# A change to a kernel

A Trainium2 kernel in raw Bass. Each change is traced through the code before it is run; then its result is given, and at the end why.

## The inputs

From the reference program:

~~~python
D_MODEL = 2048
BATCH = 1
SEQ = 256
DEPTH = 2
DEC_BATCH = 8
DEC_SEQ = 1
PAST_LEN = 2048
PAGE_SIZE = 128
MIX_WIDTH = D_MODEL
N_MEM = 256
MEM_HEADS = 4
MEM_HEAD_DIM = 128
MEM_WIDTH = MEM_HEADS * MEM_HEAD_DIM
TOK_WIDTH = MIX_WIDTH - MEM_WIDTH
FOX_HEAD_DIM = 128
FOX_HEADS = TOK_WIDTH // FOX_HEAD_DIM
RWKV_HEAD_DIM = 64
RWKV_HEADS = TOK_WIDTH // RWKV_HEAD_DIM
DECAY_LORA = 96
ICLR_LORA = 96
SHIFT_DIM = 3 * TOK_WIDTH + DECAY_LORA + ICLR_LORA
FOX_IN = 3 * TOK_WIDTH + FOX_HEADS + MEM_WIDTH + MIX_WIDTH
RWKV_IN = SHIFT_DIM + MEM_WIDTH + MIX_WIDTH
FOX_SPLITS = (TOK_WIDTH, 2 * TOK_WIDTH, 3 * TOK_WIDTH, 3 * TOK_WIDTH + FOX_HEADS, 3 * TOK_WIDTH + FOX_HEADS + MEM_WIDTH)
RWKV_SPLITS = (SHIFT_DIM, SHIFT_DIM + MEM_WIDTH)
SHIFT_SPLITS = (TOK_WIDTH, 2 * TOK_WIDTH, 3 * TOK_WIDTH, 3 * TOK_WIDTH + DECAY_LORA)
N_FOX_LAYERS = (DEPTH + 1) // 2
N_RWKV_LAYERS = DEPTH // 2
Q_BLOCK = 128
RMS_EPS = 1e-6
GN_EPS = 64e-5
NEG_INF = -1e30
~~~

The reference program's inputs, by name, type and shape:

~~~text
x_prompt: float32 [1, 256, 2048]
x_sample: float32 [8, 1, 2048]
cache_fox_k: float32 [1, 160, 128, 12, 128]
cache_fox_v: float32 [1, 160, 128, 12, 128]
cache_fox_logf: float32 [1, 160, 128, 12]
cache_mem_k: float32 [2, 8, 256, 4, 128]
cache_mem_v: float32 [2, 8, 256, 4, 128]
state_rwkv_wkv: float32 [1, 8, 24, 64, 64]
state_rwkv_shift: float32 [1, 8, 1, 4800]
page_table: int32 [8, 16]
mem_prompt: float32 [1, 256, 2048]
g_pre: float32 [2, 2048]
g_post: float32 [2, 2048]
g_mem: float32 [2, 2048]
w_mem: float32 [2, 2048, 1024]
w_o: float32 [2, 2048, 2048]
fox_w_in: float32 [1, 2048, 7180]
fox_b_f: float32 [1, 12]
rwkv_w_in: float32 [1, 2048, 7360]
rwkv_mu: float32 [1, 4800]
rwkv_w0: float32 [1, 1536]
rwkv_w_w2: float32 [1, 96, 1536]
rwkv_a0: float32 [1, 1536]
rwkv_w_a2: float32 [1, 96, 1536]
rwkv_k_k: float32 [1, 1536]
rwkv_k_a: float32 [1, 1536]
rwkv_r_k: float32 [1, 1536]
rwkv_ln_w: float32 [1, 1536]
rwkv_ln_b: float32 [1, 1536]
~~~

## The kernel

This version passes the check below. Parts that the changes do not touch are left out, as marked.

~~~python
from contextlib import ExitStack
import numpy as np
import concourse.bass as bass
from concourse import mybir
F32 = mybir.dt.float32
I32 = mybir.dt.int32
ALU = mybir.AluOpType
ACT = mybir.ActivationFunctionType
AX = mybir.AxisListType
P = 128
D = 2048
KT = D // P
NPR = 256
NS = 8
T = NPR + NS
# ... lines 16 to 24 left out
U = 256
# ... lines 26 to 33 left out
AR = 11930
# ... lines 35 to 70 left out
UNITS = [("wq", n, "q", 2 * n) for n in range(6)] + [("wqm0", n, "qm", 2 * n) for n in range(2)]
# ... lines 72 to 76 left out
    for name, unit, kind in (("wkv", 2 * n, "k"), ("wkv", 2 * n + 1, "v")):
# ... lines 78 to 99 left out
M_WO0 = 2 * len(UNITS)
UNITS += [("wo0", n, "wo", 2 * n) for n in range(8)]
M_OF = {(u[2], u[3] + t): 2 * n + t for n, u in enumerate(UNITS) for t in range(2)}
M_LORA, M_QM1, M_RKV, M_G1, M_WO1 = 88, 90, 94, 130, 146
# ... lines 104 to 109 stand in the diff
NPG = [NS if x == MS else PAGES for x in STREAMS]
KST = [sum(NPG[:n]) for n in range(N_STREAMS + 1)]
NK = KST[-1]
V_OVER = NK - KRING
K_FILLS, V_FILLS = NK // KRING, NK // VRING
# ... lines 115 to 125 left out
CST = [sum(NCH[:n]) for n in range(N_STREAMS + 1)]
# ... lines 127 to 157 left out
        for part in [(*x, n) for n in range(4)] if x[0] == "unit" else [x]:
# ... lines 159 to 162 left out
def trunk_step(nc, I, O):
    ctx = ExitStack()
    with ctx:
        def sb(name, shape, dt=F32):
            return ctx.enter_context(nc.sbuf_tensor(name, shape, dt))
        sems = {}
        def sem(name):
            if name not in sems:
                sems[name] = ctx.enter_context(nc.semaphore(name))
            return sems[name]
        xT = sb("xT", [P, KT, T])
        qT = xT
        hT = sb("hT", [P, KT, T])
        oT = sb("oT", [P, KT, T])
        gT = sb("gT", [P, KT, T])
        wring = sb("wring", [P, 2, KT * U])
# ... lines 179 to 189 left out
        arena = sb("arena", [P, AR])
# ... lines 191 to 203 left out
        psum = ctx.enter_context(nc.psum_tensor("psum", [P, 8, 512], F32))
# ... lines 205 to 226 left out
        S = r0.take(2, PAGES * FH)
# ... lines 228 to 263 left out
        sq0 = re.take(2, T)
        acc0, accg, accx, accxx, prx, inv2 = (re.take(T) for _ in range(6))
# ... lines 266 to 304 left out
        sq1, acc1 = sx[:, 0:2, :], sx[:, 2, :]
# ... lines 306 to 322 left out
        rw1 = Region(wring[:, :, :].rearrange("p a n -> p (a n)"), 2 * KT * U)
# ... lines 324 to 327 left out
        kpg = wring[:, :, :].rearrange("p a n -> p (a n)").rearrange("p (r n) -> p r n", r=NS)
        rl = Region(arena[:, late_at:late_at + 2048], 2048)
        qb1 = rl.take(3, MH * P)
        ov1 = rl.take(4 * P)
        rl2 = Region(arena[:, late2_at:late2_at + 2 * T], 2 * T)
        SM1 = rl2.take(2, 32)
        PM1 = rl2.take(96)
        mx1, dg1, ps1 = (rl2.take(32) for _ in range(3))
# ... lines 336 to 341 stand in the diff
        gpre = lambda l: gvec[:, 0, l, :]
        gpost = lambda l: gvec[:, 1, l, :]
        gmem = lambda l: gvec[:, 2, l, :]
        memv = gflat[:, 0:KT * NMEM].rearrange("p (k t) -> p k t", k=KT)
        memv0 = oT[:, :, 0:NMEM]
# ... lines 347 to 351 left out
            def do(self, ins):
                self.n += 1
                ins.then_inc(self.s, 1)
                self.eng.wait_ge(self.s, val(self.i, self.per, self.n))
# ... lines 356 to 361 left out
        near = nc.dram_tensor("near", (4, 8, BLK * BLK), F32, kind="Internal").ap()
        solvedU = nc.dram_tensor("solved_u", (4, 8, BLK * BLK), F32, kind="Internal").ap()
        solvedT = nc.dram_tensor("solved_t", (4, 8, BLK * BLK), F32, kind="Internal").ap()
        vcols = nc.dram_tensor("vcols", (2, NS, 64), F32, kind="Internal").ap()
        block = ctx.enter_context(nc.Block())
        @block.sync
        def _(sp):
            sp.dma_start(gvec[:, :, :, :].rearrange("p a l k -> p (a l k)"), I["gvec"]).then_inc(sem("vec_in"), 16)
            for c in range(4):
                sp.dma_start(xT[:, 4 * c:4 * c + 4, :], I["xT"][:, 4 * c:4 * c + 4, :]).then_inc(sem(f"x_quarter{c}"), 16)
                part = slice(4 * c * U, (4 * c + 4) * U)
                sp.dma_start(wring[:, 0, part], I["wq"][0][:, part]).then_inc(sem(f"w_quarter{c}"), 16)
            sp.dma_start(cst[:, :], I["consts"]).then_inc(sem("const_in"), 16)
            def unit(arr, index, slot, full="w_full"):
                dst = wring[:, slot, :]
                if isinstance(index, int):
                    src = arr[index]
                else:
# ... lines 380 to 385 stand in the diff
                    unit(I[name], index, u % 2, "w0_full")
                if u == 1:
                    sp.dma_start(gflat[:, 0:KT * NMEM], I["memT"].rearrange("p k t -> p (k t)")).then_inc(sem("mem_in"), 16)
                    sp.dma_start(bf[:, :], I["bf"]).then_inc(sem("vec_in2"), 16)
                    sp.dma_start(muL[:, :], I["muL"]).then_inc(sem("vec_in2"), 16)
                    sp.dma_start(lnv[:, :, :].rearrange("p a b -> p (a b)"), I["lnv"]).then_inc(sem("vec_in2"), 16)
                    sp.dma_start(shL[:, :, :], I["shL"]).then_inc(sem("vec_in2"), 16)
                if (kind, first) == ("wo", 2):
                    sp.wait_ge(sem("u_out"), 1)
# ... lines 395 to 397 left out
                    sp.dma_start(xT[:, :, :], I["xT"]).then_inc(sem("x_in2"), 16)
            sp.wait_ge(sem("p_done"), M_LORA - 2)
            for n in range(2):
                sp.dma_start(wring[:, 0, n * KT * LORA:(n + 1) * KT * LORA], I["wl"][n]).then_inc(sem("w_full0"), 16)
            sp.wait_ge(sem("p_done"), M_LORA)
            unit(I["wqm1"], 0, 1)
            def pair(index, name, dst, full):
# ... lines 405 to 409 left out
            sp.wait_ge(sem("p_done"), M_LORA + 2)
# ... lines 411 to 414 left out
            sp.wait_ge(sem("p_done"), M_QM1 + 4)
            sp.dma_start(masks, I["masks"]).then_inc(sem("masks_in"), 16)
# ... lines 417 to 429 left out
            def late_unit(v):
                sp.wait_ge(sem("p_done"), M_G1 - 3 if v == 0 else M_G1 if v < 3 else M_G1 + 2 * (v - 3) + 2)
                sp.dma_start(gunit[:, v % 3, :], I["wg1"][v] if v < 8 else I["wo1"][v - 8]).then_inc(sem(f"u_full{v % 3}"), 16)
# ... lines 433 to 444 left out
                    sp.wait_ge(sem("p_done"), M_RKV + 3 * (o + 2))
# ... lines 446 to 474 left out
            pool.wait_ge(sem("p_done"), 2)
# ... lines 476 to 492 left out
                    pool.wait_ge(sem("v_used"), n - VRING + 1)
# ... lines 494 to 502 left out
        def _(pe):
            mm = nc.tensor.matmul
            def tile(m, rhs, n):
# ... lines 506 to 510 left out
                if bank < 2:
                    pe.wait_ge(sem("p_free"), m + 1)
                for k in range(KT):
                    last = mm(psum[:, bank, 0:n], w[:, k, t * P:(t + 1) * P], rhs[:, k, 0:n], start=(k == 0), stop=(k == KT - 1))
                last.then_inc(sem("p_done"), 1)
            def half_tile(m, half, rhs, n):
                u, t, slot = m // 2, m % 2, m // 2 % 2
                if half == 0:
                    if t == 0:
                        pe.wait_ge(sem(f"w0_full{slot}"), 16 * (u // 2 + u % 2))
                    pe.wait_ge(sem("p_free"), m + 1)
# ... lines 522 to 524 left out
                if half:
                    last.then_inc(sem("p_done"), 1)
            def first_tiles():
                for c in range(4):
                    pe.wait_ge(sem(f"w_quarter{c}"), 16)
                    pe.wait_ge(sem("h_out"), c + 1)
                    for t in range(2):
# ... lines 532 to 534 left out
                        if c == 3:
                            last.then_inc(sem("p_done"), 1)
            def lora_tiles(after):
                pe.wait_ge(sem("w_full0"), 32)
                for t in range(2):
                    pe.wait_ge(sem("p_free"), M_LORA + t + 1)
                for k in range(KT):
                    if k % 4 == 0:
                        pe.wait_ge(sem("h_out"), after + k // 4 + 1)
                    for t in range(2):
                        m = M_LORA + t
                        w = wring[:, 0, t * KT * LORA:(t + 1) * KT * LORA].rearrange("p (k n) -> p k n", k=KT)
                        last = mm(psum[0:LORA, m % 2, 0:T], w[:, k, :], hT[:, k, :], start=(k == 0), stop=(k == KT - 1))
                        if k == KT - 1:
                            last.then_inc(sem("p_done"), 1)
            def memory_queries():
                for t in range(4):
# ... lines 552 to 554 left out
                    w = wring[:, slot, :].rearrange("p (k n) -> p k n", k=KT)
                    pe.wait_ge(sem("p_free"), m + 1)
                    for k in range(KT):
                        last = mm(psum[:, m % 2, 0:T], w[:, k, t % 2 * P:(t % 2 + 1) * P], hT[:, k, :], start=(k == 0), stop=(k == KT - 1))
                    last.then_inc(sem("p_done"), 1)
            def late_half(m, half):
                v, t = (m - M_G1) // 2, m % 2
                if half == 0:
                    if t == 0:
                        pe.wait_ge(sem(f"u_full{v % 3}"), 16 * (v // 3 + 1))
# ... lines 565 to 576 stand in the diff
                        pe.wait_ge(sem("n_sq"), k // 4 + 1)
                    last = mm(A[:, 0:n], ones, buf[:, k, 0:n], start=(k == 0), stop=(k == KT - 1))
                last.then_inc(sem("n_ss"), 1)
            def scores(o, keys, queries, causal):
# ... lines 581 to 623 left out
            def memory_rows(layer, h):
                pe.wait_ge(sem("p_free"), M_OF[f"m{layer}", MH + h] + 1 + 2)
                pe.wait_ge(sem(B_FREE["mr", layer, h][0]), B_FREE["mr", layer, h][1])
# ... lines 627 to 629 left out
            def value_rows(n):
                pe.wait_ge(sem("p_free"), M_OF["v", 2 * n + 1] + 1 + 2)
# ... lines 632 to 643 left out
            def step(name, *at):
                if name == "unit":
                    _, _, kind, first = UNITS[at[0]]
# ... lines 647 to 665 left out
                            pe.wait_ge(sem("p_free"), M_OF["m0", 3] + 1 + 2)
# ... lines 667 to 669 left out
                        pe.wait_ge(sem("p_free"), M_OF["k", h // 2 * 2 + 1] + 1 + 2)
                        scores(at[0], kvp[:, h % 2, 0:NPR], qT[:, h, 0:NPR], True)
                elif name == "T":
                    pe.wait_ge(sem(B_FREE["T", at[0]][0]), B_FREE["T", at[0]][1])
# ... lines 674 to 683 left out
            def spread_queries(n, c):
                x, nth = STREAMS[n], CST[n] + c
                pe.wait_ge(sem("qb_c"), nth)
                if nth < 2:
                    pe.wait_ge(sem("p_free"), M_OF["q", 4 * c + 3] + 1 + 2)
# ... lines 689 to 691 left out
                    pe.wait_ge(sem("p_free"), M_OF["qm", 3] + 1 + 2)
# ... lines 693 to 735 left out
                last.then_inc(sem("v_used"), 1)
# ... lines 737 to 742 left out
            def late_step(name, n):
                if name == "q":
                    nth = CST[-1] + n
# ... lines 746 to 761 left out
                elif name == "values":
# ... lines 763 to 772 left out
                    last.then_inc(sem("v_used"), 1)
# ... lines 774 to 778 left out
            for u in range(6):
                if u == 0:
# ... lines 781 to 783 left out
                    mm(A[:, 0:T], ones, oT[:, 4, 0:T], start=True, stop=True).then_inc(sem("n_ss"), 1)
# ... lines 785 to 805 left out
            pe.wait_ge(sem("p_free"), M_OF["q", 11] + 1 + 2)
            spread_queries(0, 2)
            for slot in range(SLOTS):
                done = V_ENDS.get(slot)
                if done is not None:
                    turn_outputs(*done)
                steps = SLOT_STEPS[slot]
                if done is not None and steps and steps[0][0] == "unit":
# ... lines 814 to 824 left out
                        denominators(n)
                for x in steps:
                    step(*x)
                for x in SPREAD_AT.get(slot, ()):
# ... lines 829 to 836 stand in the diff
            lora_tiles(8)
            memory_queries()
            def turn_of(o):
                fill, prepare, solve, late = (0 <= n < RP for n in (o + 2, o + 1, o, o - 1))
                b, a = o % 2, (o + 1) % 2
                w = runit[:, b, :].rearrange("p (k n) -> p k n", k=KT)
                def project_part(n):
                    if (o, n) in EARLY_AT:
                        late_half(M_G1 + EARLY_AT[o, n] // 2, EARLY_AT[o, n] % 2)
# ... lines 846 to 850 left out
                    if n % 4 == 0:
                        pe.wait_ge(sem("p_free"), m + 1)
# ... lines 853 to 857 left out
                    if n % 4 == 3:
                        last.then_inc(sem("p_done"), 1)
# ... lines 860 to 915 left out
                def level_d(n):
# ... lines 917 to 925 left out
                    for q in range(4):
                        x, at0, W = X[:, q // 2, :], (q % 2) * 256, Wsb[:, q * P:(q + 1) * P]
                        if n == 0:
                            U = TU16[:, q, P:2 * P]
# ... lines 930 to 986 left out
                if not prepare and fill:
                    heads = {0: "S0", 2: "T0 S1", 3: "O0", 4: "T1 S2", 5: "O1", 6: "T2 S3", 7: "O2", 8: "T3", 9: "O3"}
                    for n in range(12):
                        project_part(n)
                        for x in heads.get(n, "").split():
                            h = int(x[1])
                            nth = MH + FH + h
                            if x == "S0":
                                pe.wait_ge(sem("p_free"), M_QM1 + 4 + 2)
# ... lines 996 to 1041 left out
            pe.wait_ge(sem("lr_out"), 1)
            for o in range(-2, RP + 1):
                turn_of(o)
            for n in range(EARLY, 32):
# ... lines 1046 to 1053 stand in the diff
        def _(act):
            ac = nc.scalar.activation
            act.dma_start(wfb, I["wf"]).then_inc(sem("wf_in"), 16)
            act.sem_inc(sem("p_free"), 2)
            def tile_out(i, per, m, dst, n, func=ACT.Copy, scale=1.0, width=P, then=None):
                act.wait_ge(sem("p_done"), val(i, per, m + 1))
                ac(dst, psum[0:width, m % 2, 0:n], func, scale=scale).then_inc(sem("p_free"), 1)
            def dyn(buf, i, k):
                return buf[:, bass.ds(i + k, 1), :].rearrange("p a t -> p (a t)")
# ... lines 1063 to 1075 stand in the diff
                    act.wait_ge(sem("stored_mem"), 32)
                    act.wait_ge(sem("mr_t"), MH)
                act.wait_ge(sem("p_done"), m + 1)
                ac(kmT[:, n, :] if n < MH else mvT[:, n - MH, :], psum[:, m % 2, 0:NMEM], ACT.Copy).then_inc(sem("p_free"), 1)
                if n == 2 * MH - 1:
                    act.wait_ge(sem("p_free"), m + 1 + 2)
                    act.dma_start(O["mk"][layer], kmT[:, :, :].rearrange("p h t -> p (h t)")).then_inc(sem("stored_mem"), 16)
                    act.dma_start(O["mv"][layer], mvT.rearrange("p h t -> p (h t)")).then_inc(sem("stored_mem"), 16)
            def kv_tile(kind, m, n):
                j = n % 2
                if kind == "k" and j == 0:
# ... lines 1087 to 1089 left out
                b = 2 * (kind == "v") + j
                act.wait_ge(sem("p_done"), m + 1)
                ac(kvp[:, b, :], psum[:, m % 2, 0:T], ACT.Copy)
                ac((kS, vS)[kind == "v"][:, n, :], psum[:, m % 2, NPR:T], ACT.Copy).then_inc(sem("p_free"), 1)
                if j == 1:
                    act.wait_ge(sem("p_free"), m + 1 + 2)
# ... lines 1096 to 1104 left out
            def turned(o, causal, PTw):
                act.wait_ge(sem("at_t"), o + 1)
                act.wait_ge(sem("at_y"), o)
                if causal:
                    ac(PTw[:, 0, :], B[:, 0:NPR], ACT.Copy)
                    ac(PTw[:, 1, P:NPR], B[:, NPR + P:2 * NPR], ACT.Copy).then_inc(sem("at_pt"), 1)
                else:
                    ac(PTw[:, :, :].rearrange("p a t -> p (a t)"), B[:, :], ACT.Copy).then_inc(sem("at_pt"), 1)
            def weighed(o, dst):
                act.wait_ge(sem("at_y"), o + 1)
                ac(dst, Y[:, 0:NPR], ACT.Copy).then_inc(sem("at_o"), 1)
            def step(name, *at):
                if name == "unit":
                    _, _, kind, first = UNITS[at[0]]
                    for t in (at[1] // 2,) if at[1] % 2 else ():
# ... lines 1120 to 1124 left out
                        elif kind == "g":
                            if n == 0:
                                act.wait_ge(sem("p_done"), M_MEM1 + 1)
# ... lines 1128 to 1130 left out
                elif name == "f" and at[0] == 0:
                    act.wait_ge(sem("f_vec"), 1)
                    ac(ftmp, ftmp, ACT.Exp, scale=-1.0).then_inc(sem("f_act"), 1)
# ... lines 1134 to 1143 left out
                elif name == "mr":
                    layer, h = at
# ... lines 1146 to 1159 left out
            def queries_out(n, c):
                x, nth = STREAMS[n], CST[n] + c
# ... lines 1162 to 1172 left out
                    act.wait_ge(sem("v_used"), KST[n - 1])
# ... lines 1174 to 1180 left out
                act.wait_ge(sem("v_used"), KST[n] + (4 * part + 4 if mem else PAGES))
# ... lines 1182 to 1192 left out
            def late_step(name, n):
                if name == "q":
                    act.wait_ge(sem("qb_t"), CST[-1] + n + 1)
                    if n >= 3:
                        act.wait_ge(sem("k_used"), NK + n - 2)
                    ac(qb1[:, n % 3, :], Wp, ACT.Copy).then_inc(sem("qb_c"), 1)
# ... lines 1199 to 1201 left out
                elif name == "values":
                    act.wait_ge(sem("v_used"), NK + n + 1)
                    if n:
                        act.wait_ge(sem("ov_t"), OV_TURNS + n)
                    ac(ov1, Vp, ACT.Copy).then_inc(sem("ov_c"), 1)
                elif name == "out":
                    act.wait_ge(sem("ov_t"), OV_TURNS + n + 1)
                    src = Vp.rearrange("p (m c) -> p m c", m=4)[:, :, 0:100:33]
                    ac(o11[:, 4 * n:4 * n + 4, :], src, ACT.Copy).then_inc(sem("ov_c"), 1)
# ... lines 1211 to 1217 left out
            for u in range(6):
# ... lines 1219 to 1226 left out
                if u == 4:
                    queries_out(0, 1)
                    for nth, c in enumerate((1, 2, 0)):
                        act.wait_ge(sem("d_t"), nth + 1)
                        ac(DS.rearrange("p (n h) -> p h n", h=FH)[:, 4 * c:4 * c + 4, :],
                           (Wp, Xp, Vp)[c].rearrange("p (h n) -> p h n", h=4), ACT.Copy).then_inc(sem("lf_d"), 1)
            queries_out(0, 2)
            nth = 0
            for slot in range(SLOTS + 1):
                if slot in V_ENDS:
                    outputs_turned(*V_ENDS[slot], nth)
                    nth += 1
# ... lines 1239 to 1248 left out
                    queries_out(*x)
                if slot == MERGE_AT:
                    act.wait_ge(sem("mg_in"), 1)
                    ac(e1, e1, ACT.Exp)
# ... lines 1253 to 1259 stand in the diff
                act.wait_ge(sem("x_new"), c + 1)
                for k in range(4 * c, 4 * c + 4):
                    last = ac(hT[:, k, :], xT[:, k, :], ACT.Copy, scale=gpre(1)[:, k:k + 1])
                last.then_inc(sem("h_out"), 1)
# ... lines 1264 to 1269 left out
            ac(wlT[0:LORA, 1, :], sx[0:LORA, 1, :], ACT.Copy).then_inc(sem("lr_out"), 1)
            def turn_of(o):
# ... lines 1272 to 1279 left out
                def projected(t):
# ... lines 1281 to 1292 left out
                    act.wait_ge(sem("p_done"), m + 1)
                    ac(pb[:, t, 1:T + 1], psum[:, m % 2, 0:T], ACT.Copy)
                    ac(shout[:, 3 * (o + 2) + t, :], psum[:, m % 2, NPR - 1:T], ACT.Copy)
                    ac(pm[:, t, :], psum[:, m % 2, 0:T], ACT.Copy, scale=om[:, b, t:t + 1]).then_inc(sem("p_free"), 1)
                def level(n):
                    if solve:
                        act.wait_ge(sem("lv_w"), 3 * o + n + 1)
                        if n < 2:
                            ac(Wsb, Wp, ACT.Copy).then_inc(sem("ws_out"), 1)
                        else:
                            ac(Wsb[64:P, 0:256], Wp[64:P, 0:256], ACT.Copy).then_inc(sem("ws_out"), 1)
# ... lines 1304 to 1308 left out
                def right_side(c):
                    if solve:
                        act.wait_ge(sem("c_y"), 2 * o + c + 1)
                        ac(CT, (Y, Wp)[c][:, 0:P], ACT.Copy, scale=-1.0).then_inc(sem("ct_out"), 1)
                def right_turned(c):
                    if solve:
                        act.wait_ge(sem("c_t"), 2 * o + c + 1)
                        ac(Cn, Vp[:, c * 256:c * 256 + P], ACT.Copy).then_inc(sem("c_out"), 1)
# ... lines 1317 to 1324 left out
                if not prepare and fill:
                    own_share()
                    for x in "E0 T0 E1 p0 W0 T1 E2 W1 T2 E3 p1 W2 T3 W3 p2".split():
                        n = int(x[1])
                        nth = MH + FH + n
# ... lines 1330 to 1349 left out
                if prepare:
# ... lines 1351 to 1355 left out
                    ac(lw[:, NPR:T], lw[:, NPR:T], ACT.Exp, scale=-EXPM).then_inc(sem("ex_out"), 1)
# ... lines 1357 to 1371 left out
                if prepare:
                    act.wait_ge(sem("nm_zero"), 1)
                    act.wait_ge(sem("gm_out"), 4 * (o + 2))
                    for n in range(2):
# ... lines 1376 to 1378 left out
                        for s in range(0, P, 2 * m):
                            last = ac(NM[s:s + m, n, :, s + m:s + 2 * m], GM[s:s + m, a, :, s + m:s + 2 * m], ACT.Copy)
# ... lines 1381 to 1392 left out
            for n in range(EARLY, 32):
                if n % 2:
                    tile_out(None, 1, M_G1 + n // 2, gT[:, n // 2, :], T, func=ACT.Silu)
                if n in LATE:
# ... lines 1397 to 1403 stand in the diff
                act.dma_start(O["yT"][:, 4 * c * T:(4 * c + 4) * T], xT[:, 4 * c:4 * c + 4, :].rearrange("p k t -> p (k t)"))\
                    .then_inc(sem("stored_y"), 16)
            act.wait_ge(sem("stored_y"), 64)
            act.wait_ge(sem("stored_lf"), 16)
# ... lines 1408 to 1412 left out
        def _(dve):
            v_ = nc.vector
            tt, ts, stt = v_.tensor_tensor, v_.tensor_scalar, v_.scalar_tensor_tensor
# ... lines 1416 to 1420 left out
            def inverse_root(o, n, buf):
                dve.wait_ge(sem("n_ss"), o + 1)
                ts(buf[:, 0:n], A[:, 0:n], 1.0 / D, RMS_EPS, ALU.mult, ALU.add).then_inc(sem("n_ms"), 1)
# ... lines 1424 to 1429 left out
            def largest_score(o, causal, nm_):
# ... lines 1431 to 1442 left out
                ts(nm_, mxk, -1.0, None, ALU.mult).then_inc(sem("at_m"), 1)
# ... lines 1444 to 1450 left out
            def step(name, *at):
                if name == "f" and at[0] == 0:
# ... lines 1453 to 1459 left out
                    tt(fpT, fpT, ftmp, ALU.subtract).then_inc(sem("f_vec"), 1)
# ... lines 1461 to 1478 left out
                    dve.wait_ge(sem("p_free"), M_OF["v", FH - 1] + 1 + 2)
# ... lines 1480 to 1488 left out
                    dve.wait_ge(sem("p_free"), M_OF["g", 4 * c + 3] + 1 + 2)
# ... lines 1490 to 1542 left out
            def less_largest(n):
# ... lines 1544 to 1549 left out
                s3 = S[:, n % 2, :].rearrange("p (g h) -> p g h", h=FH)
# ... lines 1551 to 1564 left out
            def merge():
# ... lines 1566 to 1570 left out
                tt(e2, selfS, mall, ALU.subtract).then_inc(sem("mg_in"), 1)
# ... lines 1572 to 1586 left out
            def memory_samples():
# ... lines 1588 to 1598 left out
                dve.wait_ge(sem("k_used"), NK + NS)
# ... lines 1600 to 1602 left out
                ts(dg1[0:32, :], ident[0:32, 0:32], m121[0:32, 0:1], None, ALU.mult).then_inc(sem("sm_dg"), 1)
                dve.wait_ge(sem("sm_mb"), n + 1)
                tt(SM1, SM1, A[:, 256:288].unsqueeze(1).to_broadcast([P, 2, 32]), ALU.subtract).then_inc(sem("sm_sub"), 1)
                dve.wait_ge(sem("sm_e"), n + 1)
                v_.tensor_reduce(ps1, PM1[:, 0:64].rearrange("p (t c) -> p c t", t=2), AX.X, ALU.add).then_inc(sem("sm_ps"), 1)
# ... lines 1608 to 1610 left out
                ch.do(tt(oT[:, FH:KT, NPR:T], o11.rearrange("p m h -> p h m"), rden1.rearrange("p m h -> p h m"), ALU.mult))
            def gated(c):
                rows4 = slice(4 * c, 4 * c + 4)
                dve.wait_ge(sem("p_free"), M_G1 + 4 * c + 4 + 2)
                split = min(max(EARLY // 2, rows4.start), rows4.stop)
                for src, a, b in ((sg, rows4.start, split), (gT, split, rows4.stop)):
# ... lines 1617 to 1656 stand in the diff
            def residual(c, buf):
                rows4 = slice(4 * c, 4 * c + 4)
                ch.do(tt(oT[:, rows4, :], oT[:, rows4, :], buf.unsqueeze(1).to_broadcast([P, 4, T]), ALU.mult))
                return tt(xT[:, rows4, :], xT[:, rows4, :], oT[:, rows4, :], ALU.add)
            quad, total = oT[:, 0:4, :], oT[:, 4:8, :]
            for c in range(4):
                dve.wait_ge(sem(f"x_quarter{c}"), 16)
                x4 = xT[:, 4 * c:4 * c + 4, :]
                if c == 0:
                    ch.do(tt(total, x4, x4, ALU.mult))
                else:
                    ch.do(tt(quad, x4, x4, ALU.mult))
                    ch.do(tt(total, total, quad, ALU.add))
            ch.do(tt(total[:, 0:2, :], total[:, 0:2, :], total[:, 2:4, :], ALU.add))
            tt(total[:, 0, :], total[:, 0, :], total[:, 1, :], ALU.add).then_inc(sem("n_acc"), 1)
            inverse_root(0, T, rs)
            def queries_normed(n):
                m = M_OF["q", n]
                dve.wait_ge(sem("p_done"), m + 1)
                stt(qT[:, n, :], psum[:, m + 4 if 2 <= m < 4 else m % 2, 0:T], SCALE, rs, ALU.mult, ALU.mult).then_inc(sem("p_free"), 1)
# ... lines 1677 to 1695 left out
            tt(Fs, Fs, lfT, ALU.subtract).then_inc(sem("lf_fs"), 1)
# ... lines 1697 to 1706 left out
            dve.wait_ge(sem("p_done"), 12)
# ... lines 1708 to 1712 left out
            for slot in range(SLOTS):
                if FIRST <= slot < NK:
# ... lines 1715 to 1725 left out
                        largest(n)
                for x in SLOT_STEPS[slot]:
                    step(*x)
                if slot == MERGE_AT:
# ... lines 1730 to 1738 stand in the diff
            dve.wait_ge(sem("n_ms"), 3)
            dve.wait_ge(sem("n_ss"), 6)
            ch.do(tt(prx, inv2, B[:, 0:T], ALU.mult))
            ch.do(tt(prx, prx, Xp[:, 0:T], ALU.add))
# ... lines 1743 to 1746 left out
            ch.do(stt(prx, accx, 2.0, prx, ALU.mult, ALU.add))
            ch.do(ts(prx, prx, 0.0, 1.0 / D, ALU.max, ALU.mult))
            ch.do(ts(inv2, prx, RMS_EPS, None, ALU.add))
            v_.reciprocal(inv2, inv2).then_inc(sem("n_ms"), 1)
            ch.do(v_.memset(pb[:, :, 0:1], 0.0))
            def shift(x, rows_, p_, prev, mu, dst):
                p_ = p_[0:rows_, :]
                cur = p_[:, 1:T + 1]
                tt(df[0:rows_, 0:NPR], p_[:, 0:NPR], cur[:, 0:NPR], ALU.subtract)
                ch.do(tt(df[0:rows_, NPR:T], prev, cur[:, NPR:T], ALU.subtract))
# ... lines 1757 to 1759 left out
            for t in range(2):
                dve.wait_ge(sem("p_done"), M_LORA + t + 1)
                tt(pb[0:LORA, t, 1:T + 1], psum[0:LORA, (M_LORA + t) % 2, 0:T], inv2[0:LORA], ALU.mult).then_inc(sem("p_free"), 1)
            dve.wait_ge(sem("p_free"), M_LORA + 2 + 2)
# ... lines 1764 to 1767 left out
            for t in range(4):
                dve.wait_ge(sem("p_done"), M_QM1 + t + 1)
                stt(qT1[:, t, :], psum[:, (M_QM1 + t) % 2, 0:T], SCALE, inv2, ALU.mult, ALU.mult).then_inc(sem("p_free"), 1)
# ... lines 1771 to 1774 left out
            dve.wait_ge(sem("p_free"), M_QM1 + 4 + 2)
# ... lines 1776 to 1778 left out
            def turn_of(o):
# ... lines 1780 to 1787 left out
                s3 = x3(s0[:, a, :])
                zt = x3(Z[:, 0, :])
                def level(n):
                    dve.wait_ge(sem("lv_d"), 3 * o + n + 1)
                    x = X.rearrange("p b (q n) -> p (b q) n", q=2)
                    if n == 0:
                        tt(TU, TU16, x, ALU.subtract).then_inc(sem("tu_out"), 1)
                    else:
                        tt(TU[0:64, :, 0:64], TU[0:64, :, 0:64], x[0:64, :, 0:64], ALU.subtract)
                        tt(TU[:, :, P:2 * P], TU[:, :, P:2 * P], x[:, :, P:2 * P], ALU.subtract).then_inc(sem("tu_out"), 1)
# ... lines 1798 to 1800 left out
                    dve.wait_ge(sem("p_free"), M_RKV + 3 * (o + 1) + 3 + 2)
# ... lines 1802 to 1814 left out
                def decays():
# ... lines 1816 to 1818 left out
                    first = c3(cc[:, 0:NPR])[:, :, 0:64]
# ... lines 1820 to 1870 left out
                def normed():
# ... lines 1872 to 1874 left out
                    stt(oT[:, o - 1, :], yT, lnv[:, o - 1, 1:2], oT[:, o - 1, :], ALU.add, ALU.add).then_inc(sem("pair_done"), 1)
# ... lines 1876 to 1899 left out
                if prepare:
                    matrix(2)
                    matrix(3)
                    tt(zt, s3, bs(kk), ALU.mult).then_inc(sem("z_in"), 1)
# ... lines 1904 to 1909 left out
                    tt(s3, s3, zt, ALU.add).then_inc(sem("ss_out"), 1)
                    dve.wait_ge(sem("ss_out"), o + 2)
                    tt(zt, s3, bs(r), ALU.mult).then_inc(sem("z_in"), 1)
# ... lines 1913 to 1915 left out
                    v_.tensor_reduce(ys[:, a, :], x3(Z[:, 1, :]), AX.X, ALU.add).then_inc(sem("prepared"), 1)
# ... lines 1917 to 1919 left out
                if solve:
# ... lines 1921 to 1926 left out
                    ch.do(tt(ST, S0p, Xp[:, 256 + P:512], ALU.add))
                    stt(ST, ST, sc4[:, b, 3:4], blockones, ALU.mult, ALU.mult).then_inc(sem("st_out"), 1)
            dve.wait_ge(sem("masks_in"), 16)
            for o in range(-1, RP + 1):
# ... lines 1931 to 1940 stand in the diff
            dve.wait_ge(sem("n_rt"), 5)
            ch.do(v_.reciprocal(rs1, rs1))
            for c in range(4):
                residual(c, rs1).then_inc(sem("x_out"), 1)
_OUTS = {"yT": (P, KT * T), "mk": (2, P, MH * NMEM), "mv": (2, P, MH * NMEM), "fk": (P, FH * T), "fv": (P, FH * T),
         "lf": (FH, T), "sh": (P, SHT * 9), "wp": (RP, P, P), "ws": (RP, P, NS * 64)}
def kernel(**inputs):
# ... lines 1948 to 1952 left out
    def units(w, cols=U):
# ... lines 1954 to 2003 left out
    arrays, I, O = {}, {}, {}
    for n, a in A_.items():
        a = np.ascontiguousarray(a)
        arrays["in_" + n] = a
        I[n] = nc.dram_tensor("in_" + n, a.shape, mybir.dt.from_np(a.dtype), kind="ExternalInput").ap()
    for n, shape in _OUTS.items():
        O[n] = nc.dram_tensor("out_" + n, shape, F32, kind="ExternalOutput").ap()
# ... lines 2011 to 2028 left out
~~~

## The check

Each version is built for the chip and then run in the instruction-level simulator with its race detector on. The run must end, and the outputs must be finite and agree with the reference within bounds. A version can fail by a data race, a semaphore race, a deadlock, NaN or inf, wrong values, a read of memory that it has not written, or a refusal by the build. The simulator fills memory that was never written with NaN and refuses most reads of bytes that still belong to an earlier tile. The race detector takes semaphore waits and drains, with what follows from them, as order. Queue order serves between TensorE's matmuls and transposes, except in the row-tile case below; on another engine it does not order a compute instruction's write after an earlier compute instruction's read, whatever the distance. It also counts as data races, when nothing orders them, two engines on one PSUM bank and 32-partition quadrant, reads included; two matmuls from different row tiles of one tiling mode into one bank and quadrant; and two Pool instructions in which different Q7 cores both read or both write the same 16 partitions, the cores being counted from each operand's start partition. A wait on an engine's compute instruction covers its earlier compute instructions. Most reads of SBUF or PSUM bytes last written under another tensor's name are refused, padding included.

## Change 1, to the kernel above

~~~diff
--- before.py
+++ after.py
@@ -104,6 +104,15 @@
 U_LORA, U_QM1, U_G1, U_WO1 = 44, 46, 48, 56
 assert M_WO0 == 72 and 2 * len(UNITS) == M_LORA
 M_MEM1 = M_OF["m1", 7]
+TH = T // 2
+PLAIN0 = 2
+FEW = [(0, v) for v in range(PLAIN0, 8)] + [(1, v) for v in range(8)]
+FEW0 = 8 - PLAIN0
+Q1, Q2, Q6, Q4, Q5, Q7, Q3 = range(7)
+def tiles_in_turn(layer):
+    units = [(2 * v, 2 * v + 1) if layer == 0 and v < PLAIN0 else (2 * v + 1, 2 * v) for v in range(8)]
+    return [n for pair in units for n in pair]
+TILES = [tiles_in_turn(layer) for layer in range(2)]
 MS = NS
 STREAMS = (0, 1, 2, 3, 4, 5, 6, 7, MS)
 N_STREAMS = len(STREAMS)
@@ -336,6 +345,25 @@
         rden1, o11 = (rl2.take(NS, MH) for _ in range(2))
         m121 = rl2.take(1)
         gunit = kvr[:, 0:3 * KT * U].rearrange("p (r n) -> p r n", r=3)
+        wsum = wring[:, :, :].rearrange("p a (s k n) -> p a s k n", s=4, k=KT // 2)
+        tsum = hT[:, :, :].rearrange("p k t -> p (k t)").rearrange("p (s k t) -> p s k t", s=4, k=KT // 2)
+        u1, u2, u3, u4 = (arena[:, n * TH:(n + 1) * TH] for n in range(4))
+        def few_slot(i):
+            layer, v = FEW[i]
+            return (v - PLAIN0) % 3 if layer == 0 else (v + 8) % 3
+        def few_full(i):
+            layer, v = FEW[i]
+            return (sem(f"g_full{few_slot(i)}"), 16 * ((v - PLAIN0) // 3 + 1)) if layer == 0 else \
+                (sem(f"u_full{few_slot(i)}"), 16 * ((v + 8) // 3 + 1))
+        def few_weights(i):
+            w = gunit[:, few_slot(i), :].rearrange("p (k n) -> p k n", k=KT)
+            lo, hi = w[:, 0:KT // 2, :], w[:, KT // 2:KT, :]
+            return lo[:, :, 0:P], hi[:, :, 0:P], lo[:, :, P:U], hi[:, :, P:U]
+        def few_inputs():
+            lo, hi = gT[:, 0:KT // 2, :], gT[:, KT // 2:KT, :]
+            return lo[:, :, 0:TH], lo[:, :, TH:T], hi[:, :, 0:TH], hi[:, :, TH:T]
+        def few_bank(i, q):
+            return psum[:, 2 + 3 * (i % 2) + q // 3, q % 3 * TH:(q % 3 + 1) * TH]
         LATE = {n + EARLY: ("q", n) for n in range(NS)}
         LATE.update({21: ("max", 0), 22: ("spread", 0), 23: ("values", 0), 24: ("den", 0), 25: ("out", 0), 27: ("values", 1),
                      29: ("out", 1)})
@@ -380,6 +408,13 @@
                     src = arr[bass.ds(index, 1)].rearrange("a p n -> (a p) n")
                 sp.dma_start(dst[:, 0:src.shape[1]], src).then_inc(sem(f"{full}{slot}"), 16)
             for u, (name, index, kind, first) in enumerate(UNITS):
+                if kind == "wo" and index >= PLAIN0:
+                    sp.wait_ge(sem("v_used"), NK)
+                    if index >= PLAIN0 + 3:
+                        sp.wait_ge(sem("p_done"), M_WO0 + 2 * (index - 3) + 2)
+                    slot = (index - PLAIN0) % 3
+                    sp.dma_start(gunit[:, slot, :], I[name][index]).then_inc(sem(f"g_full{slot}"), 16)
+                    continue
                 if u >= 2:
                     sp.wait_ge(sem("p_done"), 2 * u - 2)
                 if u:
@@ -565,12 +600,37 @@
                     pe.wait_ge(sem("p_free"), m + 1)
                 w = gunit[:, v % 3, :].rearrange("p (k n) -> p k n", k=KT)
                 for k in range(8 * half, 8 * half + 8):
-                    if m == M_WO1 and k % 4 == 0:
-                        pe.wait_ge(sem("u_out"), 2 + k // 4)
-                    last = mm(psum[:, m % 2, 0:T], w[:, k, t * P:(t + 1) * P], (hT if m < M_WO1 else gT)[:, k, :],
+                    last = mm(psum[:, m % 2, 0:T], w[:, k, t * P:(t + 1) * P], hT[:, k, :],
                               start=(k == 0), stop=(k == KT - 1))
                 if half:
                     last.then_inc(sem("p_done"), 1)
+            def few_products(i):
+                layer, v = FEW[i]
+                a11, a12, a21, a22 = few_weights(i)
+                b11, b12, b21, b22 = few_inputs()
+                s1, s2, s3, s4 = (wsum[:, i % 2, n, :, :] for n in range(4))
+                t1, t2, t3, t4 = (tsum[:, n, :, :] for n in range(4))
+                pe.wait_ge(*few_full(i))
+                if i >= 2:
+                    pe.wait_ge(sem("y_out"), 2 * (i - 1))
+                def product(q, w, x):
+                    for k in range(KT // 2):
+                        last = mm(few_bank(i, q), w[:, k, :], x[:, k, :], start=(k == 0), stop=(k == KT // 2 - 1))
+                    return last
+                if i == FEW0:
+                    pe.wait_ge(sem("u_out"), 3)
+                product(Q1, a11, b11)
+                if i == FEW0:
+                    pe.wait_ge(sem("u_out"), 5)
+                product(Q2, a12, b21)
+                pe.wait_ge(sem("t_sum"), 4 * (layer + 1))
+                product(Q4, a22, t4)
+                pe.wait_ge(sem("w_sum"), 4 * i + 3)
+                product(Q6, s2, t2).then_inc(sem("few_y"), 1)
+                product(Q5, s1, t1)
+                product(Q7, s3, t3).then_inc(sem("few_y"), 1)
+                pe.wait_ge(sem("w_sum"), 4 * i + 4)
+                product(Q3, s4, b22).then_inc(sem("p_done"), 2)
             def sum_squares(o, buf, n):
                 for k in range(KT):
                     if k % 4 == 0:
@@ -829,8 +889,10 @@
                     spread_queries(*x)
             turn_outputs(*V_ENDS[SLOTS])
             pe.wait_ge(sem("u_out"), 1)
-            for m in range(M_WO0, M_WO0 + 16):
+            for m in range(M_WO0, M_WO0 + 2 * PLAIN0):
                 tile(m, gT, T)
+            for i in range(FEW0):
+                few_products(i)
             for n, (out, total) in enumerate(((Xp, accxx), (A, acc0), (B, accg), (Wp, accx))):
                 pe.wait_ge(sem("n_acc"), n + 2)
                 mm(out[:, 0:T], ones, total, start=True, stop=True).then_inc(sem("n_ss"), 1)
@@ -1046,8 +1108,8 @@
                 late_half(M_G1 + n // 2, n % 2)
                 if n in LATE:
                     late_step(*LATE[n])
-            for n in range(32):
-                late_half(M_WO1 + n // 2, n % 2)
+            for i in range(FEW0, FEW0 + 8):
+                few_products(i)
             pe.wait_ge(sem("n_acc"), 6)
             mm(A[:, 0:T], ones, acc1, start=True, stop=True).then_inc(sem("n_ss"), 1)
         @block.scalar
@@ -1063,13 +1125,21 @@
             def root(o, buf):
                 act.wait_ge(sem("n_ms"), o + 1)
                 ac(buf, buf, ACT.Sqrt).then_inc(sem("n_rt"), 1)
-            def output_tile(layer, m, n):
-                sq, nth = (sq0, sq1)[layer], 16 * layer + n
-                act.wait_ge(sem("p_done"), m + 1)
-                ac(oT[:, n, :], psum[:, m % 2, 0:T], ACT.Copy, scale=gpost(layer)[:, n:n + 1])
-                if n >= 2:
+            def output_tile(layer, j):
+                sq, nth, n = (sq0, sq1)[layer], 16 * layer + j, TILES[layer][j]
+                if layer == 0 and j < 2 * PLAIN0:
+                    m = M_WO0 + j
+                    act.wait_ge(sem("p_done"), m + 1)
+                    ac(oT[:, n, :], psum[:, m % 2, 0:T], ACT.Copy, scale=gpost(layer)[:, n:n + 1])
+                    if j >= 2:
+                        act.wait_ge(sem("sq_used"), nth - 1)
+                    ac(sq[:, j % 2, :], psum[:, m % 2, 0:T], ACT.Square).then_inc(sem("p_free"), 1)
+                    return
+                act.wait_ge(sem("y_out"), j - 2 * PLAIN0 + 1 if layer == 0 else 2 * FEW0 + j + 1)
+                if j >= 2:
                     act.wait_ge(sem("sq_used"), nth - 1)
-                ac(sq[:, n % 2, :], psum[:, m % 2, 0:T], ACT.Square).then_inc(sem("p_free"), 1)
+                ac(sq[:, j % 2, :], oT[:, n, :], ACT.Square)
+                ac(oT[:, n, :], oT[:, n, :], ACT.Copy, scale=gpost(layer)[:, n:n + 1]).then_inc(sem("p_free"), 1)
             def memory_tile(layer, m, n):
                 if layer and n == 0:
                     act.wait_ge(sem("at_s"), MH)
@@ -1253,7 +1323,7 @@
                     ac(e2, e2, ACT.Exp).then_inc(sem("mg_e"), 1)
             act.wait_ge(sem("u_out"), 1)
             for n in range(16):
-                output_tile(0, M_WO0 + n, n)
+                output_tile(0, n)
             act.wait_ge(sem("n_ms"), 3)
             ac(rsx, inv2, ACT.Sqrt).then_inc(sem("n_rt"), 1)
             for c in range(4):
@@ -1397,7 +1467,7 @@
                     late_step(*LATE[n])
             act.wait_ge(sem("u_out"), 5)
             for n in range(16):
-                output_tile(1, M_WO1 + n, n)
+                output_tile(1, n)
             root(4, rs1)
             for c in range(4):
                 act.wait_ge(sem("x_out"), c + 1)
@@ -1617,40 +1687,91 @@
                     if a < b:
                         last = tt(gT[:, a:b, :], oT[:, a:b, :], src[:, a:b, :], ALU.mult)
                 last.then_inc(sem("u_out"), 1)
-            def output_sums(layer, n):
-                nth = 16 * layer + n
+            def input_sums(layer, part):
+                b11, b12, b21, b22 = few_inputs()
+                t1, t2, t3, t4 = (tsum[:, n, :, :] for n in range(4))
+                done = lambda n: dve.wait_ge(sem("t_sum"), 4 * layer + n)
+                if part == 0:
+                    tt(t1, b12, b11, ALU.subtract).then_inc(sem("t_sum"), 1)
+                    return
+                done(1)
+                tt(t2, b22, t1, ALU.subtract).then_inc(sem("t_sum"), 1)
+                done(2)
+                tt(t4, b21, t2, ALU.subtract).then_inc(sem("t_sum"), 1)
+                tt(t3, b22, b12, ALU.subtract).then_inc(sem("t_sum"), 1)
+            def weight_sums(i):
+                layer, v = FEW[i]
+                a11, a12, a21, a22 = few_weights(i)
+                s1, s2, s3, s4 = (wsum[:, i % 2, n, :, :] for n in range(4))
+                dve.wait_ge(*few_full(i))
+                if layer == 0 or v >= 2:
+                    dve.wait_ge(sem("p_done"), (M_WO0, M_WO1)[layer] + 2 * (v - 1))
+                tt(s1, a21, a22, ALU.add).then_inc(sem("w_sum"), 1)
+                tt(s3, a11, a21, ALU.subtract).then_inc(sem("w_sum"), 1)
+                dve.wait_ge(sem("w_sum"), 4 * i + 1)
+                tt(s2, s1, a11, ALU.subtract).then_inc(sem("w_sum"), 1)
+                dve.wait_ge(sem("w_sum"), 4 * i + 3)
+                tt(s4, a12, s2, ALU.subtract).then_inc(sem("w_sum"), 1)
+            def joined(i):
+                layer, v = FEW[i]
+                y0, y1 = oT[:, 2 * v, :], oT[:, 2 * v + 1, :]
+                q = lambda n: few_bank(i, n)
+                dve.wait_ge(sem("few_y"), 2 * i + 1)
+                ch.do(v_.tensor_copy(u1, q(Q1)))
+                ch.do(tt(u2, u1, q(Q6), ALU.add))
+                tt(y0[:, 0:TH], u1, q(Q2), ALU.add)
+                dve.wait_ge(sem("few_y"), 2 * i + 2)
+                ch.do(tt(u3, u2, q(Q7), ALU.add))
+                tt(y1[:, 0:TH], u3, q(Q4), ALU.add)
+                tt(y1[:, TH:T], u3, q(Q5), ALU.add).then_inc(sem("y_out"), 1)
+                ch.do(tt(u4, u2, q(Q5), ALU.add))
+                dve.wait_ge(sem("p_done"), (M_WO0, M_WO1)[layer] + 2 * v + 2)
+                tt(y0[:, TH:T], u4, q(Q3), ALU.add).then_inc(sem("y_out"), 1)
+            def few_units(layer):
+                first = PLAIN0 if layer == 0 else 0
+                for v in range(first, 8):
+                    i = FEW.index((layer, v))
+                    if v < 7:
+                        weight_sums(i + 1)
+                    for j in (2 * v - 2, 2 * v - 1) if v else ():
+                        output_sums(layer, j)
+                    joined(i)
+                for j in (14, 15):
+                    output_sums(layer, j)
+            def output_sums(layer, j):
+                nth, n = 16 * layer + j, TILES[layer][j]
                 if layer == 0:
                     x = xT[:, n, :]
-                    if n == 0:
+                    if j == 0:
                         ch.do(tt(accxx, x, x, ALU.mult))
                     else:
                         ch.do(tt(prx, x, x, ALU.mult))
                         last = tt(accxx, accxx, prx, ALU.add)
-                        if n == 15:
+                        if j == 15:
                             last.then_inc(sem("n_acc"), 1)
                         else:
                             ch.do(last)
-                dve.wait_ge(sem("p_free"), (M_WO0, M_WO1)[layer] + n + 1 + 2)
-                s, total = (sq0, sq1)[layer][:, n % 2, :], (acc0, acc1)[layer]
-                last = v_.tensor_copy(total, s) if n == 0 else tt(total, total, s, ALU.add)
+                dve.wait_ge(sem("p_free"), (M_WO0, M_WO1)[layer] + j + 1 + 2)
+                s, total = (sq0, sq1)[layer][:, j % 2, :], (acc0, acc1)[layer]
+                last = v_.tensor_copy(total, s) if j == 0 else tt(total, total, s, ALU.add)
                 if layer:
                     last.then_inc(sem("sq_used"), 1)
                     dve.wait_ge(sem("sq_used"), nth + 1)
                     return
-                if n == 15:
+                if j == 15:
                     last.then_inc(sem("n_acc"), 1)
                 g = gsq[:, n:n + 1]
-                last = ts(accg, s, g, None, ALU.mult) if n == 0 else stt(accg, s, g, accg, ALU.mult, ALU.add)
+                last = ts(accg, s, g, None, ALU.mult) if j == 0 else stt(accg, s, g, accg, ALU.mult, ALU.add)
                 last.then_inc(sem("sq_used"), 1)
                 dve.wait_ge(sem("sq_used"), nth + 1)
-                if n == 15:
+                if j == 15:
                     dve.sem_inc(sem("n_acc"), 1)
-                if n == 0:
+                if j == 0:
                     ch.do(tt(accx, xT[:, n, :], oT[:, n, :], ALU.mult))
                 else:
                     ch.do(tt(prx, xT[:, n, :], oT[:, n, :], ALU.mult))
                     last = tt(accx, accx, prx, ALU.add)
-                    if n == 15:
+                    if j == 15:
                         last.then_inc(sem("n_acc"), 1)
                     else:
                         ch.do(last)
@@ -1730,9 +1851,14 @@
                     merge()
             memory_outputs()
             tt(gT[:, FH:KT, NPR:T], oT[:, FH:KT, NPR:T], gT[:, FH:KT, NPR:T], ALU.mult).then_inc(sem("u_out"), 1)
+            dve.wait_ge(sem("u_out"), 1)
+            input_sums(0, 0)
+            input_sums(0, 1)
+            weight_sums(0)
             dve.wait_ge(sem("x_in2"), 16)
-            for n in range(16):
-                output_sums(0, n)
+            for j in range(2 * PLAIN0 - 2):
+                output_sums(0, j)
+            few_units(0)
             dve.wait_ge(sem("n_ss"), 4)
             ch.do(ts(inv2, A[:, 0:T], 1.0 / D, RMS_EPS, ALU.mult, ALU.add))
             v_.reciprocal(inv2, inv2).then_inc(sem("n_ms"), 1)
@@ -1931,10 +2057,17 @@
                 turn_of(o)
             dve.wait_ge(sem("pair_done"), RP)
             memory_samples()
-            for c in range(4):
-                gated(c)
-            for n in range(16):
-                output_sums(1, n)
+            weight_sums(FEW0)
+            gated(0)
+            gated(1)
+            gated(2)
+            dve.wait_ge(sem("u_out"), 3)
+            dve.wait_ge(sem("p_done"), M_WO1)
+            input_sums(1, 0)
+            gated(3)
+            dve.wait_ge(sem("u_out"), 5)
+            input_sums(1, 1)
+            few_units(1)
             dve.sem_inc(sem("n_acc"), 1)
             dve.wait_ge(sem("n_ss"), 7)
             ts(rs1, A[:, 0:T], 1.0 / D, RMS_EPS, ALU.mult, ALU.add).then_inc(sem("n_ms"), 1)
~~~

### Trace

1. The hunks in order.
 - Constants: TH=132, PLAIN0=2, FEW (14 entries), FEW0=6, product numbers Q1..Q3, and TILES.
 - Views: `wsum` over wring, `tsum` over hT, `u1..u4` over arena[0:528], and `few_*` over gunit, gT and PSUM banks 2 to 7.
 - SP: wo0 units 2 to 7 go to gunit on `g_full{slot}`.
 - PE: `few_products`. It replaces tiles from M_WO0+4 in layer 0 and all of wo1.
 - ACT: `output_tile` now reads oT in place on `y_out`.
 - DVE: `input_sums`, `weight_sums`, `joined`, `few_units`; `output_sums` is reindexed; the two call sites change.

2. Shapes. hT holds 16*264=4224 floats per partition and 4*8*132=4224. A wring slot holds 4096 and 4*8*128=4096. `few_bank` ends at 3*132=396 columns, under 512. For i=0 the banks are 2, 3, 4 and for i=1 they are 5, 6, 7. Each matmul stays in one bank, and the products within a bank run one after another, so a `start` clears only the written-bits of finished sums, as the Trainium skill's PSUM page describes. The layout holds.

3. Algebra. s1=a21+a22, s2=s1-a11, s3=a11-a21, s4=a12-s2; t1=b12-b11, t2=b22-t1, t3=b22-b12, t4=b21-t2. `few_weights` returns low/first, high/first, low/second, high/second, so y0 needs a11·b11+a12·b21, which is Q1+Q2. u2=Q1+Q6, u3=u2+Q7, and y1 left is u3+Q4 because t4 has its sign turned. y1 right is u3+Q5 and y0 right is u2+Q5+Q3. These are the right values.

4. SP and gunit. Index 2, 3, 4 go to slots 0, 1, 2 after `v_used` NK. Index 5 returns to slot 0 after p_done M_WO0+6. Few unit 0 (v=2) ends with `then_inc(sem("p_done"), 2)`, giving M_WO0+4+2=M_WO0+6. Before that product PE waited for `w_sum` 4i+4, so the DVE reads of the slot are covered too. In layer 1, v=0 has slot 2 and u_full2 at 48, the third fill (2, 5, 8). Do the late fills respect the users? Unit 11 waits M_G1+18=M_WO1+2, after few unit 6. They do.

5. wsum. `weight_sums(0)` writes wring slot 0 after p_done M_WO0+2, when wo unit 0 is done. i=1 waits M_WO0+4 and slot 1 is free. i=2 waits M_WO0+6, after few unit 0. The lora load into slot 0 waits M_LORA-2=86=M_WO0+14, which is few i=4, the last even one of layer 0; i=5 uses slot 1, and that is reloaded only at 88. Layer 1 starts after `memory_samples`. No overlap appears in the printed lines.

6. tsum. Layer 0 goes t1→1, t2→2, t4→3, t3→4, and PE waits 4 before Q4. Layer 1 starts at 5, `done(1)` asks 5, and PE asks 8. `input_sums(1, 0)` overwrites hT only after p_done M_WO1, when all gate tiles have read it. gT rows 0 to 7 need u_out 3, which `gated(1)` gives; rows 8 to 15 need u_out 5, waited for in both users. The order is closed.

7. PSUM reuse. PE waits `y_out` 2*(i-1) for i>=2: i=2 waits 2, i=7 waits 12, i=13 waits 24, each being the end of `joined(i-2)`. Does DVE meet PE in a bank? Bank 2 (or 5) is read after few_y 2i+1, with Q6 finished as its last product; bank 3 (or 6) after 2i+2; bank 4 (or 7) after p_done. At i=0, tile M_WO0+3 has waited for ACT's p_free, and u_out 1 covers DVE. No bank conflict follows.

8. `joined` temporaries. u1 is read by `tt(y0[:, 0:TH], u1, ...)` without its own increment, but the next `ch.do` on u3 waits for a later DVE instruction and so covers it before the next unit rewrites u1. u2, u3 and u4 are covered likewise. Other users of arena[0:528] are in left-out lines, and nothing is concluded there.

9. `output_tile` beyond the plain tiles. For layer 0, j=4: wait y_out 1, tile n=TILES[0][4]=5, which is y1 of v=2. j=5 waits 2 and takes n=4. Layer 1, j=15: 12+16=28, n=14. The indices are right. Now the two writes:
 `ac(sq[:, j % 2, :], oT[:, n, :], ACT.Square)`
 `ac(oT[:, n, :], oT[:, n, :], ACT.Copy, scale=...).then_inc(sem("p_free"), 1)`
 The first reads oT[:, 5, :] at j=4; the second writes the same 264 columns on all partitions. Is there a wait between them? The waits on `y_out` and `sq_used` both stand before the Square. The Square carries no increment, and no drain follows. The removed form read PSUM in both instructions and wrote oT and sq separately, so it had no such pair.

10. Does ACT's queue close it? The stated check takes queue order as order only between TensorE instructions and says that on another engine a write is not ordered after an earlier read. The Copy's own read is inside one instruction and is harmless, but the Square's read is another instruction. Nothing later can help, since the p_free increment follows the write. The pair occurs at j=4 to 15 of layer 0 and for all 16 tiles of layer 1, on every schedule.

11. Remaining places. `output_sums` waits p_free M_WO0+j+3, matching 2 initial plus one per tile. sq slot j%2 is rewritten after sq_used nth-1, with nth=j: j=4 waits 3, meaning tile 2 consumed. Across layers PE's last few unit meets its y_out values without a cycle: SP needs v_used, DVE needs g_full and p_done, PE needs w_sum, in falling index order.

12. Forecast. Counts, algebra and banks hold in the printed lines. The certain fault is the unordered write after read on oT between Square and the in-place Copy on ACT, expected first at tile j=4 of layer 0, reported as a data race.

Verdict before the run: it fails with a data race (chance of passing: 8 in 100).

### Result

The version passed the check.

## Why change 1 passed

A near version failed with a data race:

~~~text
RaceCondition: Single-core race (core 0)
WRITE(hT) without proper synchronization with prior op READ(hT) which is PE instruction #4497, but this WRITE is only synchronized with PE instructions through #4496.
Prior Instruction I-10088 :  PE Matmult wait:S[p_free]>=146 out=[dt.float32@psum_set+512:[[4096, 128], [1, 264]]] in=[dt.float32@hT_set:[[4224, 128], [1, 264]], dt.float32@kvr_set+4224:[[12864, 128], [1, 128]]] start_tensor_calc=True stop_tensor_calc=False tile_size=(128, 128) tile_position=(0, 0) 
[cut]
~~~

From that version to this one:

~~~diff
--- before.py
+++ after.py
@@ -2061,7 +2061,8 @@
             gated(0)
             gated(1)
+            gated(2)
             dve.wait_ge(sem("u_out"), 3)
+            dve.wait_ge(sem("p_done"), M_WO1)
             input_sums(1, 0)
-            gated(2)
             gated(3)
             dve.wait_ge(sem("u_out"), 5)
~~~

The easiest place to break is hT. `tsum` lays the input sums over hT while PE's layer 1 gate tiles still read it. The order comes from `dve.wait_ge(sem("p_done"), M_WO1)` before `input_sums(1, 0)`. Since M_WO1 is 146, it waits for tile 145, the last gate tile.

The near version lacks that wait. The read in its message waits for p_free 146, so m=145. Its output at +512 is bank 1, and its weights at `kvr_set+4224` are slot 1 plus 128 columns, which is v=7, t=1. It reads hT from offset 0, so k=0.

The likely write is t1, which covers hT rows 0 to 3; the message names only a write to hT. Coverage stops at #4496, one instruction earlier. This fits `memory_samples`, which likely waits on the late "out" step at n=29, just before this tile's first half at n=30. `gated(1)` waits only for p_free 140, and `u_out` 3 adds nothing about PE.

The order of `gated(2)` is no cure: it waits for p_free 144, so tiles up to 141. The rule is the checker's: a DVE write needs a wait that covers PE's earlier read.

On a chip. No chip run of this version is shown, and a pass in the simulator leaves that open.

The trace in hindsight. Steps 10 and 12 went wrong; what step 9 says of the two writes and the missing wait is true. They called the pair `ac(sq[:, j % 2, :], oT[:, n, :], ACT.Square)` and the in-place `ac(oT[:, n, :], oT[:, n, :], ACT.Copy` a race certain on every schedule. No wait does stand between them, yet the run accepted the pair. The stated queue rule was carried over to a Copy that itself reads the bytes it overwrites, and that read was dismissed as harmless instead of weighed. Likely the Copy's own read matters to how the detector orders the pair; no message shows the mechanism.

The Trainium skill calls ScalarE's queue strict FIFO but says that back-to-back ACTIVATEs overlap, so it does not alone prove the pair. The printed code could only have flagged the pair as doubtful, not certain.

Step 6 did reach the real risk and quoted the right count, p_done M_WO1. The counts in steps 4, 5 and 7 hold on recount.

To carry over. When a new view overlays an operand that TensorE still reads, work out which tile's completion each wait before the first overlay write covers, up to the last reader. Do not call a ScalarE read followed by an in-place rewrite of the same bytes a certain race for this checker.
